# A change to a kernel

A Trainium2 kernel in raw Bass. Each change is traced through the code before it is run; then its result is given, and at the end why.

## The inputs

From the reference program:

~~~python
D_MODEL = 1024
BATCH = 1
SEQ = 256
DEPTH = 2
PLE_DIM = 256
D_FF = 2816
LN_EPS = 1e-5
DEEPNORM_ALPHA = (2 * DEPTH) ** 0.25
DEEPNORM_BETA = (8 * DEPTH) ** -0.25
MACARON_W = 0.5
RW_HEADS = 8
RW_HEAD = 64
RW_WIDTH = RW_HEADS * RW_HEAD
RW_DECAY_LORA = 64
RW_AAA_LORA = 64
RW_GATE_LORA = 160
RW_GN_EPS = 1e-5 * RW_HEAD
GLA_HEADS = 4
GLA_DK = 64
GLA_DV = 128
GLA_GATE_LORA = 16
GLA_GATE_NORM = 16.0
GLA_CHUNK = 64
GDN_HEADS = 4
GDN_DK = 128
GDN_DV = 128
GDN_CONV = 4
GDN_CHUNK = 64
HEAD_NORM_EPS = 1e-6
L2_EPS = 1e-6
N_BRANCH = 3
BRANCH_WIDTH = 512
RW_SPLITS = (RW_WIDTH, RW_WIDTH, RW_WIDTH, RW_DECAY_LORA, RW_AAA_LORA, RW_GATE_LORA)
GLA_SPLITS = (GLA_HEADS * GLA_DK, GLA_HEADS * GLA_DK, GLA_HEADS * GLA_DV, GLA_GATE_LORA, GLA_HEADS * GLA_DV)
GDN_QKV = GDN_HEADS * (2 * GDN_DK + GDN_DV)
GDN_SPLITS = (GDN_QKV, GDN_HEADS, GDN_HEADS, GDN_HEADS * GDN_DV)
RW_IN = sum(RW_SPLITS)
D_IN = sum(GROUP_SPLITS)
GRID_W = 64
CTX_LEN = 256
N_MIXERS = 2
def setup_inputs(seed=0):
    out = dict(first_inputs(seed))
    for name, value in second_inputs(seed + 1).items():
        if name != "x":
            out[name + "_2"] = value
    return out
def setup_inputs(seed=0):
    import zlib
    import numpy as np
    out = dict(_drawn_inputs(seed))
    spreads = {}
    factors = {'rw_w2': 8.0,
     'rw_a0': 8.0,
     'rw_a2': 3.638,
     'rw_k_k': 8.0,
     'rw_k_a': 8.0,
     'rw_r_k': 3.361,
     'rw_gn_g': 8.0,
     'rw_gn_b': 8.0,
     'gla_gk_w2': 8.0,
     'gla_norm_g': 8.0,
     'gdn_a_log': 3.57,
     'gdn_norm_g': 8.0,
     'ctx_2': 2.802,
     'norm_mix_w_2': 3.761,
     'attn_q_norm_2': 8.0,
     'attn_k_norm_2': 8.0,
     'hgrn_out_norm_2': 6.819,
     'norm_ffn_w_2': 3.311}
    for name, (base, spread) in spreads.items():
        noise = np.random.default_rng([zlib.crc32(name.encode()), seed]).standard_normal(out[name].shape)
        drawn = base * np.exp(spread * noise) if base else spread * noise
        out[name] = jnp.asarray(drawn.astype(out[name].dtype))
    for name, factor in factors.items():
        out[name] = (out[name] * factor).astype(out[name].dtype)
    return out
~~~

## The kernel

This version passes the check below. Parts that the changes do not touch are left out, as marked.

~~~python
from contextlib import ExitStack
import numpy as np
import concourse.bass as bass
from concourse import mybir
F32 = mybir.dt.float32
U32 = mybir.dt.uint32
ACT = mybir.ActivationFunctionType
ALU = mybir.AluOpType
AX = mybir.AxisListType
P = 128
D = 1024
KT = D // P
# ... lines 13 to 21 left out
RING = 3
# ... lines 23 to 82 left out
def two_blocks(nc, a, out):
    ctx = ExitStack()
    with ctx:
# ... lines 86 to 245 left out
        ring = sb("ring", [P, RING, 8, 512])
# ... lines 247 to 287 left out
        def gate_rows_at(then):
            return lambda b: then() if b == 2 else None
        block_parts = []
        ffn_blocks = []
        ffn_banks = []
        forget_blocks = []
        forget_banks = []
        def block_due(n):
            return 16 * sum(block_parts[n % RING:n + 1:RING])
        def sp_program(eng):
            sp = Side(eng)
            blocks = [0]
            def load(*parts):
                n = blocks[0]
                eng.wait_ge(block_used, sp.due(block_used))
                for k0, c0, src in parts:
                    kk, w = src.shape[1], src.shape[2]
                    if k0 is None:
                        dst = ring[:, n % RING].rearrange("p k n -> p (k n)")[:, 0:kk * w].rearrange(
                            "p (k n) -> p k n", n=w)
                    else:
                        dst = ring[:, n % RING, k0:k0 + kk, c0:c0 + w]
                    eng.dma_start(dst, src).then_inc(block_landed[n % RING], 16)
                blocks[0] += 1
                block_parts.append(len(parts))
            def ffn(w_gate, g0, w_up, u0, w_down, modulation=None, marks=(), streams=1):
                mine = []
                ffn_blocks.append(mine)
                def loaded():
                    for h in range(2):
                        if len(mine) - 1 - h in marks:
                            modulation(h)
                for b in range(FT // 2):
                    mine.append(blocks[0])
                    load((0, 0, k_rows(w_gate, g0 + 256 * b, 256)), (0, 256, k_rows(w_up, u0 + 256 * b, 256)))
                    loaded()
                for half in range(2 * streams):
                    for k0 in range(0, FT, 8):
                        mine.append(blocks[0])
                        load((0, 0, k_rows(w_down, 512 * (half % 2), 512)[:, k0:min(k0 + 8, FT)]))
                        loaded()
            def wide(w, c0, n):
                for c in range(c0, c0 + n, 512):
                    load((0, 0, k_rows(w, c, min(512, c0 + n - c))))
            first_loads(eng, load, wide, ffn)
            second_loads(load, wide, ffn)
            for tt in range(2):
                eng.wait_ge(left_half_done, tt + 1)
                eng.wait_ge(right_half_done, tt + 1)
                eng.dma_start(out[0, tt * P:(tt + 1) * P, :], xtok[:, tt]).then_inc(result_stored, 16)
            eng.wait_ge(result_stored, 32)
        W = a["w_in"]
        RW0, GLA0, GDN0, GATE0 = 0, 1824, 3376, 5432
        def first_loads(eng, load, wide, ffn):
            homes = [0, 0]
            ring_blocks = iter(ADA_RING)
            def modulation(n):
                for _ in range(n):
                    m = next(ring_blocks)
                    wide(a["ada_w_2"][m // 12], m % 12 * 512, 512)
            def modulation_half(h):
                m = ADA_HOME[homes[h]]
                if homes[h]:
                    eng.wait_ge(ada_half_used[h], homes[h])
                homes[h] += 1
                eng.dma_start(f_ada[:, 4 * h:4 * h + 4], k_rows(a["ada_w_2"][m // 12], m % 12 * 512, 512)[:, 4 * h:4 * h + 4]
                              ).then_inc(ada_landed[h], 16)
            for l in range(DEPTH):
                ffn(a["ffn_w1"][l, 0], 0, a["ffn_w3"][l, 0], 0, a["ffn_w2"][l, 0], modulation_half, HOME_LOADS[2 * l])
                modulation(TRANSITION[l][0].count("ring"))
                load((0, 0, k_rows(W[l], 1536, 288)), (0, 288, k_rows(W[l], GLA0 + 1024, 16)),
                     (0, 304, k_rows(W[l], GDN0 + 1536, 8)))
                wide(W[l], 0, 1536)
                wide(W[l], GLA0, 1024)
                wide(W[l], GLA0 + 1040, 512)
                wide(W[l], GDN0, 1536)
                for n in range(3):
                    wide(W[l], GATE0 + 1024 * n, 1024)
                    if n == 2:
                        wide(W[l], GDN0 + 1544, 512)
                    load((None, 0, k_rows(a["w_branch"][l, n], 0, 1024)))
                wide(a["w_o"][l], 0, 1024)
                ffn(a["ffn_w1"][l, 1], 0, a["ffn_w3"][l, 1], 0, a["ffn_w2"][l, 1], modulation_half, HOME_LOADS[2 * l + 1])
                load((None, 0, k_rows(a["ple_w_proj"][l], 0, 1024)))
                wide(a["ple_w_gate"][l], 0, 1024)
        class Tensor(Side):
            def __init__(self, eng):
                super().__init__(eng)
                self.blocks = self.ada = self.homes = self.ffns = 0
                self.to_release = 0
                self.landed = {}
            def mm(self, o, lhsT, rhs, start=True, stop=True):
                return self.e.matmul(o, lhsT, rhs, start=start, stop=stop, skip_group_check=True)
            def turn(self, o, x, n=P):
                return self.e.transpose(o, x, ident[0:n, 0:n])
            def idle_turns(self, bank, n):
                for _ in range(n):
                    self.mm(bank[:, 0:P], ident, ident)
            def idle_in(self, ring_, n):
                self.wait_ge(ring_.freed, ring_.next_free())
                self.idle_turns(ring_.banks[ring_.opened % 4], n)
            def release(self, mm):
                if self.to_release:
                    self.to_release -= 1
                    mm.then_inc(block_used, 1)
            def block(self, parts=1):
                n = self.blocks % RING
                self.landed[n] = self.landed.get(n, 0) + 16 * parts
                self.wait_ge(block_landed[n], self.landed[n])
                self.blocks += 1
                return ring[:, n]
            def used(self):
                self.to_release += 1
        def pe_program(eng):
            pe = Tensor(eng)
            pe.sem_inc(block_used, pe.up(block_used, RING))
            pe.wait_ge(ident_landed, pe.due(ident_landed, 16))
            first_pe(pe)
            second_pe(pe)
        def pe_turn_x(pe, tts, banks):
            for tt, src in tts:
                for q in range(2):
                    pe.wait_ge(x_ready, pe.due(x_ready))
                    pe.wait_ge(banks[q].freed, banks[q].next_free())
                    bank = banks[q].free_bank()
                    for k in range(4):
                        kt = 4 * q + k
                        mm = pe.turn(bank[:, k * P:(k + 1) * P], src[:, kt * P:(kt + 1) * P])
                        if k == 0:
                            pe.release(mm)
                        if k == 3:
                            mm.then_inc(banks[q].filled, 1)
        def pe_T(pe, blk, banks, c0, widths, T=SEQ, x=None):
            x = xT if x is None else x
            per = 512 // T
            for g in range(0, len(widths), per):
                pe.wait_ge(banks.freed, banks.next_free())
                bank = banks.free_bank()
                mine = widths[g:g + per]
                for j, w in enumerate(mine):
                    for k in range(KT):
                        mm = pe.mm(bank[0:w, j * T:(j + 1) * T], blk[:, k, c0:c0 + w],
                                   x[:, k, 0:T], k == 0, k == KT - 1)
                        if j == k == 0:
                            pe.release(mm)
                        if j == len(mine) - 1 and k == KT - 1:
                            mm.then_inc(banks.filled, 1)
                    c0 += w
        def pe_tok(pe, blk, banks, c0, w, lhs, tts=(0, 1), K=KT, start=True, last=True, opened=None):
            if opened is None:
                opened = []
                for _ in tts:
                    pe.wait_ge(banks.freed, banks.next_free())
                    opened.append(banks.free_bank())
            for tt, bank in zip(tts, opened):
                for k in range(K):
                    mm = pe.mm(bank[:, 0:w], lhs(k, tt), blk[:, k, c0:c0 + w], start and k == 0, last and k == K - 1)
                    if k == 0:
                        pe.release(mm)
                    if last and k == K - 1:
                        mm.then_inc(banks.filled, 1)
            return opened
        def x_lhs(k, tt):
            return xT[:, k, tt * P:(tt + 1) * P]
        GROUPS = ((0, 4), (4, 8), (8, 11))
        DOWN_ORDER = (1, 2, 6, 5, 3, 4, 7)
# ... lines 454 to 667 left out
        def dve_T(dve, f, t):
# ... lines 669 to 671 left out
            if t < 11:
                B = up_parts(ring[:, n % RING])
                T1, T2, T4 = ffns[f].T_views(t)
            else:
                p0, p1 = GROUPS[(t - 11) % 3]
                B = down_parts(ring[:, n % RING], p1 - p0)
# ... lines 678 to 905 left out
        def act_ln_turn(act, l, n, tt, qs, between=None, product=False, home=False):
            for q in qs:
                act.wait_ge(to_act.filled, to_act.next_filled())
                bank = to_act.filled_bank()
                for k in range(4):
# ... lines 911 to 918 left out
                    if product and q and k == 1:
                        act_ada_product(act, home, act_step)
# ... lines 921 to 936 left out
        def act_transition(act, l, n, early=None, middle=None):
# ... lines 938 to 941 left out
            products = TRANSITION[l][n]
            for kind in products[:-1]:
                act_ada_product(act, kind == "home")
            act_ln_turn(act, l, n, 0, (0, 1), lambda: act_std(act, 1), len(products) > 0, products[-1:] == ("home",))
# ... lines 946 to 951 left out
        def pe_transition(pe, l, n, early=None, middle=None):
            products = TRANSITION[l][n]
            if early:
                early()
            for kind in products[:-1]:
                pe_ada_product(pe, kind == "home")
            pe_turn_x(pe, X2[:1], (to_act, to_act))
            if products:
                pe_ada_product(pe, products[-1] == "home")
# ... lines 961 to 2591 left out
            pool.e.dma_start(p_tok[:], a["p"][l, 0].rearrange("(t p) d -> p t d", p=P)).then_inc(p_landed, 16)
        def pe_ple_turn(pe):
            pe.wait_ge(p_landed, pe.due(p_landed, 16))
            pe.wait_ge(to_act.freed, to_act.next_free())
            bank = to_act.free_bank()
            for k in range(2):
                for tt in range(2):
                    o = k * SEQ + tt * P
                    mm = pe.turn(bank[:, o:o + P], p_tok[:, tt, k * P:(k + 1) * P])
                    if k and tt:
                        mm.then_inc(to_act.filled, 1)
        def pe_ple_projection(pe):
            pe.wait_ge(p_T_ready, pe.due(p_T_ready))
            blk = pe.block()
            wide2 = blk.rearrange("p k n -> p (k n)").rearrange("p (k n) -> p k n", n=D)
            for half in range(2):
                pe_tok(pe, wide2, to_act, half * 512, 512, lambda k, tt: p_T[:, k, tt * P:(tt + 1) * P], K=2)
            pe.used()
        def pe_ple_gate(pe, between_tiles=None, between_halves=None):
            pe.wait_ge(xT_ready, pe.due(xT_ready))
            blocks = [pe.block(), pe.block()]
            for tt in range(2):
                if tt and between_tiles:
                    between_tiles()
                for half, blk in enumerate(blocks):
                    if tt and half and between_halves:
                        between_halves()
                    pe_tok(pe, blk, to_act, 0, 512, x_lhs, (tt,))
                    if tt:
                        pe.used()
        def act_ple_turn(act):
            act.wait_ge(to_act.filled, to_act.next_filled())
            bank = to_act.filled_bank()
            ins = act.e.copy(p_T[:], bank[:].rearrange("p (k t) -> p k t", k=2))
            ins.then_inc(to_act.freed, act.up(to_act.freed))
            act.wait_ge(to_act.freed, act.sent(to_act.freed))
            act.sem_inc(p_T_ready, act.up(p_T_ready))
        def act_ple_keep(act, dst, f, half, tt):
            act.wait_ge(to_act.filled, to_act.next_filled())
            bank = to_act.filled_bank()
            act.e.activation(dst[:, half, tt], bank[:], f).then_inc(to_act.freed, act.up(to_act.freed))
            act.wait_ge(to_act.freed, act.sent(to_act.freed))
        def act_ple_projection(act):
            for half in range(2):
                for tt in range(2):
                    act_ple_keep(act, p_proj, ACT.Identity, half, tt)
        def act_ple_gate(act, between_tiles=None, between_halves=None):
            for tt in range(2):
                for half in range(2):
                    if tt and half and between_halves:
                        between_halves()
                    act_ple_keep(act, p_gate, ACT.Sigmoid, half, tt)
                    act.sem_inc(ple_ready, act.up(ple_ready))
                if tt == 0:
                    if between_tiles:
                        between_tiles()
                    act_prepare_sqrt(act)
                    act_std(act, 1)
        def dve_ple(dve):
            v = nc.vector
            def gated(half, tt, x):
                dve.wait_ge(ple_ready, dve.due(ple_ready))
                ins = v.tensor_tensor(p_gate[:, half, tt], p_gate[:, half, tt], p_proj[:, half, tt], ALU.mult)
                ins.then_inc(dve_step, dve.up(dve_step))
                dve.wait_ge(dve_step, dve.sent(dve_step))
                v.tensor_tensor(x, x, p_gate[:, half, tt], ALU.add).then_inc(dve_step, dve.up(dve_step))
                dve.wait_ge(dve_step, dve.sent(dve_step))
            return gated
        HID = FT * 512 + 1024
        xn = [at(HID, 2, D), at(F_END, 2, D)]
        xn_tiles = [xn[0], at(12 * 512, 2, D)]
        MIX_W, FFN_W, ADA_B = 0, 16, 32
        mod = modp[:, 0:DEPTH * 96].rearrange("p (l a s) -> p l a s", l=DEPTH, s=2)
        Amod = modp[:, 208:272].rearrange("p (l w k s) -> p l w k s", l=DEPTH, w=2, k=KT)
        lbc = modp[:, 272:304]
        lb, omlb = lbc[:, 0:8], lbc[:, 8:16]
        stream_tok = (xtok, ctok)
        SH1, SC1, GT1, SH2, SC2, GT2 = range(6)
        ADA_BLOCKS = DEPTH * 6 * D // 512
        ada_rows = at(arena_cols - 4 * P, 4, P)
        ln_rows = at(arena_cols - 5 * P, P)
# ... lines 2673 to 2680 stand in the diff
        ADA_RING = [n for n, kind in enumerate(ADA_KINDS) if kind == "ring"]
        assert len(ADA_KINDS) == ADA_BLOCKS and len(ADA_HOME) == sum(len(x) for x in HOME_LOADS)
        def ada_streams(i):
            n = ADA_HOME[i]
            return (0, 1) if n // 12 == 0 or n % 12 < 4 else (0,)
        def ada_sum(i, s):
            if i % 2:
                return xT[:, 4 + 2 * s:6 + 2 * s, SEQ:512]
            return f_ada_sum[:, s].rearrange("p (a b) -> p a b", a=2)
        ada_scaled = xT[:, 2:4, SEQ:512]
        def pool_ada(pool, f, after_first=None):
            e = pool.e
            pool.wait_ge(x_sums, x_sums_before(f) + 1)
            first = sum(len(x) for x in HOME_LOADS[:f])
            for i in range(first, first + len(HOME_LOADS[f])):
                if i >= 2:
                    pool.wait_ge(ada_used, i - 1)
                streams = ada_streams(i)
                for h in range(2):
                    pool.wait_ge(ada_landed[h], pool.due(ada_landed[h], 16))
                    for k in range(4 * h, 4 * h + 4):
                        w_ = f_ada[:, k].rearrange("p (a b) -> p a b", a=2)
                        scaled = []
                        for s in streams:
                            last = s == streams[-1]
                            out_ = ada_sum(i, s) if k == 0 else w_ if last else ada_scaled
                            if last and len(streams) == 2:
                                pool.wait_ge(pool_step, scaled[0])
                            e.tensor_scalar(out_, w_, c_wide[:, k, s:s + 1], None, ALU.mult).then_inc(pool_step, pool.up(pool_step))
                            scaled.append(pool.sent(pool_step))
                        for s in streams:
                            if k:
                                pool.wait_ge(pool_step, scaled[s])
                                acc = ada_sum(i, s)
                                e.tensor_tensor(acc, acc, w_ if s == streams[-1] else ada_scaled, ALU.add
                                                ).then_inc(pool_step, pool.up(pool_step))
                        if k:
                            pool.wait_ge(pool_step, pool.sent(pool_step) - len(streams) + 1)
                    pool.wait_ge(pool_step, pool.sent(pool_step))
                    pool.sem_inc(ada_half_used[h], pool.up(ada_half_used[h]))
                pool.sem_inc(ada_summed, pool.up(ada_summed))
                if i == first and after_first:
                    after_first()
        def pe_ada_product(pe, home=False):
            if home:
                pe.wait_ge(ada_summed, pe.due(ada_summed))
                pe.wait_ge(to_act.freed, to_act.next_free())
                bank = to_act.free_bank()
                streams = ada_streams(pe.homes)
                for s in streams:
                    for j in range(4):
                        mm = pe.mm(bank[32 * j:32 * j + 32, 0:P], pick[:, 31 - s:63 - s],
                                   ada_sum(pe.homes, s)[:, j // 2, j % 2 * P:j % 2 * P + P], s == 0, s == streams[-1])
                mm.then_inc(to_act.filled, 1)
                pe.homes += 1
                return
            blk = pe.block()
            pe.wait_ge(to_act.freed, to_act.next_free())
            bank = to_act.free_bank()
            for k in range(KT):
                for j in range(4):
                    mm = pe.mm(bank[32 * j:32 * j + 32, 0:P], c_wide[:, k], blk[:, k, j * P:(j + 1) * P],
                               k == 0, k == KT - 1)
                    if k == j == 0:
                        pe.release(mm)
                    if k == KT - 1 and j == 3:
                        mm.then_inc(to_act.filled, 1)
            pe.used()
        def pe_ada_turn(pe):
            pe.wait_ge(ada_rows_ready, pe.due(ada_rows_ready))
            pe.wait_ge(to_act.freed, to_act.next_free())
            bank = to_act.free_bank()
            pe.turn(bank[:, 0:P], ada_rows[:, pe.ada % 4]).then_inc(to_act.filled, 1)
            pe.ada += 1
        def with_conditions(then, turn, ready):
            def between(b):
                if b == 1:
                    turn()
                if b == 2:
                    ready()
# ... lines 2761 to 2769 left out
        def act_ada_product(act, home=False, done=to_act.freed):
# ... lines 2771 to 2775 left out
            if home:
# ... lines 2777 to 3421 left out
        def pe_forget7(pe, first, count):
# ... lines 3423 to 3437 left out
            for b in range(count):
# ... lines 3439 to 3492 left out
        def dve_forget_T(dve, g):
# ... lines 3494 to 3496 left out
            B = forget_parts(ring[:, n % RING])
# ... lines 3498 to 4141 left out
        def first_pe(pe):
            pe_turn_x(pe, X2, (to_act, to_act))
            for l in range(DEPTH):
                last = l == DEPTH - 1
                ada = [ffn_ada(marks, lambda: pe_ada_product(pe, True), lambda: pe_ada_turn(pe)) for marks in IN_FFN[l]]
# ... lines 4147 to 4158 left out
        def first_act(act):
            act_turn_x(act, X2)
            act.sem_inc(ffn_x_ready, act.up(ffn_x_ready))
            for l in range(DEPTH):
                last = l == DEPTH - 1
                ada = [ffn_ada(marks, lambda: act_ada_product(act, True), lambda: act_ada_turn(act)) for marks in IN_FFN[l]]
# ... lines 4165 to 4293 left out
~~~

## The check

Each version is built for the chip and then run in the instruction-level simulator with its race detector on. The run must end, and the outputs must be finite and agree with the reference within bounds. A version can fail by a data race, a semaphore race, a deadlock, NaN or inf, wrong values, a read of memory that it has not written, or a refusal by the build. The simulator fills memory that was never written with NaN and refuses most reads of bytes that still belong to an earlier tile.

## Change 1, to the kernel above

~~~diff
--- before.py
+++ after.py
@@ -2673,8 +2673,8 @@
         lb_rows = at(arena_cols - 5 * P, P)
         IN_DOWN = 12
         IN_FFN = (((5, 7, 9), (4, 6, 9)), ((4, 6, 9), (4, 6, 8, 10, IN_DOWN)))
-        TRANSITION = ((("home", "home", "ring", "ring"), (), ("home",) * 3, ()), (("home", "home", "ring"), (), (), ()))
-        HOME_LOADS = ((2, 4, 6, 8, 10), (0, 2, 4, 6, 8, 10), (0, 2, 4, 6, 8), (0, 2, 4, 6, 8))
+        TRANSITION = ((("home",) * 3, (), ("home",) * 3, ()), (("home",) * 4, (), (), ()))
+        HOME_LOADS = ((0, 2, 4, 6, 8, 10), (0, 2, 4, 6, 8, 10), (0, 2, 4, 6, 8, 10, 12), (0, 2, 4, 6, 8))
         ADA_KINDS = [kind for l in range(DEPTH) for n in range(2)
                      for kind in ("home",) * len(IN_FFN[l][n]) + TRANSITION[l][2 * n]]
         ADA_HOME = [n for n, kind in enumerate(ADA_KINDS) if kind == "home"]
~~~

### Trace

1. The hunk alters two constants. `TRANSITION`: layer 0 slot 0 goes from home, home, ring, ring to three homes; layer 1 slot 0 goes from home, home, ring to four homes. `HOME_LOADS`: entry 0 gains mark 0, entry 2 gains marks 10 and 12. Touched: `ADA_KINDS`, `ADA_HOME`, `ADA_RING`, the `f_ada` loads on SP, the ring block count, semaphores `ada_landed`, `ada_half_used`, `ada_used`, `ada_summed`, and the order of `to_act` bank users.

2. Does the assert hold? `ADA_BLOCKS` = 2·6·1024/512 = 24. Kinds are now (3+3)+(3+3)+(3+4)+(5+0) = 24. All are home, and `HOME_LOADS` has 6+6+7+5 = 24 marks. Before it was 7+6+6+5 = 24 kinds with 21 homes against 5+6+5+5 = 21. The assert `len(ADA_KINDS) == ADA_BLOCKS and len(ADA_HOME) == sum(...)` holds.

3. Do ring blocks on SP and PE still match? SP runs `modulation(TRANSITION[l][0].count("ring"))`, now 0 in both layers, so `next(ring_blocks)` is never called. PE takes `pe.block()` in `pe_ada_product` only for kinds that are not home, also none. The two sides agree.

4. Are the streams right for blocks that moved from ring to home? `ada_streams(i)` gives (0, 1) for n 0 to 15 and (0,) for 16 to 23. PE then closes with `s == streams[-1]`, so each group starts and stops. Whether stream 1 is needed for 16 and above rests on consumers left out; ring products covered whatever `c_wide` holds.

5. New mark 0 in the first FFN: half 0 of home 0 loads after block 0, half 1 after block 1. Before, they loaded after blocks 2 and 3. `pe.sem_inc(block_used, ..., RING)` grants blocks 0 to 2 at once, so half 0 gains no freedom. Half 1 loses the wait for the fourth block, that is the first release. Whether `f_ada[:, 4:8]` shares bytes with something alive then depends on its placement, which is left out. This stays open.

6. FFN 0 throttling: loads at 0, 2, 4, 6, 8, 10, products at marks 5, 7, 9. At block 10, home 5 half 0 waits `ada_half_used[0]` ≥ 5, so Pool must finish half 0 of home 4, which waits `ada_used` ≥ 3. Those are products 0 to 2, the last at mark 9. Blocks through 10 are already issued, and the unchanged FFN 1 entry has the same load marks with its third product also at 9. Nothing there needs the transition before SP moves on.

7. FFN 2 (layer 1, first FFN) gets seven loads, homes 12 to 18. Prior totals: FFN 0 uses 3+3 products, FFN 1 uses 3+3, so 12 products precede it. `IN_FFN[1][0]` = (4, 6, 9) adds three, reaching 15 by the end of the FFN; the other four are in `TRANSITION[1][0]`.

8. Marks: `ffn` issues 11 up blocks and 2·3 down blocks, indices 0 to 16 (FT = 2816/128 = 22). Home 17 loads half 0 at block 10. It waits `ada_half_used[0]` ≥ 17, home 16 half 0 used, for which Pool waits `ada_used` ≥ 15. That is met by the mark 9 product, so SP passes.

9. Mark 12: after block 12, `modulation(0)` runs for home 18, with `homes[0]` = 18: `eng.wait_ge(ada_half_used[h], homes[h])` needs 18, so Pool must have consumed half 0 of home 17. Pool at i = 17 first executes `pool.wait_ge(ada_used, i - 1)`, value 16. Can 16 be reached? Only 15 products lie in or before the FFN. The sixteenth, home 15, is the first home of the transition.

10. Could that product run while SP is stopped? SP is one instruction stream and stands before `load` of blocks 13 to 16. PE needs them for the down projection through `self.wait_ge(block_landed[n], ...)`, and `pe_transition` follows the FFN. The line that raises `ada_used` is left out, but the target i − 1 with two sum buffers by `i % 2` fits one count per finished home product. The cycle is: SP waits on Pool's use of home 17, Pool on product 15, PE on block 13, block 13 on SP.

11. Does the older code avoid this? FFN 2 had five loads, the last relative index 4 at mark 8, needing only relative product 1. FFN 1's sixth load needs relative product 2. Only a seventh load needs relative product 3, so the new mark 12 closes the cycle. FFN 3 has five loads and is unaffected.

12. Ranking: the circular wait at block 12 of the third FFN is present on every schedule. The early half 1 load in step 5 is only possible and rests on unseen placement. The forecast is a hang, with SP, Pool and PE stopped in layer 1's first FFN.

Verdict before the run: it deadlocks (chance of passing: 5 in 100).

### Result

The version deadlocked.

~~~text
DeadlockException: Deadlock detected!
simulate(): machine quiescent with 9 timeline(s) still parked — deadlock:
  Core 0: SP waits for PL, PL waits for ACT, ACT waits for PE, PE waits for SP.
  Core 0: SP is stuck at I-302 (DMACopy, kernel.py:353): ada_half_used0 (Sem110) is 17 and must be >= 18. PL I-25630 (EventSemaphore, just before kernel.py:2709) would add 1, but comes 8 instructions after I-25615, where PL is stuck; 6 more instructions would add to it.
  Core 0: PL is stuck at I-25615 (EventSemaphore, just before kernel.py:2709): ada_used (Sem107) is 15 and must be >= 16. ACT I-15524 (EventSemaphore, just before kernel.py:2773) would add 1, but comes 15 instructions after I-15502, where ACT is stuck; 8 more instructions would add to it.
  Core 0: ACT is stuck at I-15502 (EventSemaphore, just before kernel.py:663): down_products (Sem239) is 28 and must be >= 29. PE I-6186 (Matmult, kernel.py:380) would add 1, but comes 3 instructions after I-6183, where PE is stuck; 69 more instructions would add to it.
  Core 0: PE is stuck at I-6183 (EventSemaphore, just before kernel.py:380): block_landed0 (Sem253) is 576 and must be >= 592. SP I-304 (DMACopy, kernel.py:310) would add 16, but comes 1 instruction after I-302, where SP is stuck; 45 more instructions would add to it.
  Core 0: DVE is stuck at I-20358 (TensorTen
~~~

## Trying a fix

Steps 8 to 10 found this cycle. SP needs ada_half_used0 at 18, has 17; PL needs ada_used at 16, has 15; ACT needs down_products at 29; PE needs block_landed0 at 592. Home product 15 must move inside the FFN, ahead of block 13.

~~~diff
--- before.py
+++ after.py
@@ -2673,6 +2673,6 @@
         lb_rows = at(arena_cols - 5 * P, P)
         IN_DOWN = 12
-        IN_FFN = (((5, 7, 9), (4, 6, 9)), ((4, 6, 9), (4, 6, 8, 10, IN_DOWN)))
-        TRANSITION = ((("home",) * 3, (), ("home",) * 3, ()), (("home",) * 4, (), (), ()))
+        IN_FFN = (((5, 7, 9), (4, 6, 9)), ((3, 5, 7, 9), (4, 6, 8, 10, IN_DOWN)))
+        TRANSITION = ((("home",) * 3, (), ("home",) * 3, ()), (("home",) * 3, (), (), ()))
         HOME_LOADS = ((0, 2, 4, 6, 8, 10), (0, 2, 4, 6, 8, 10), (0, 2, 4, 6, 8, 10, 12), (0, 2, 4, 6, 8))
         ADA_KINDS = [kind for l in range(DEPTH) for n in range(2)
~~~

Products 12 to 15 now run inside the FFN, so ada_used reaches 16 without block 13 and SP passes mark 12. Kinds and home loads both stay 24. Home 18 then waits only for product 16 in the transition, as home 11 does for product 9. The risk is the left-out ffn_ada, which may not suit mark 3 or a fourth product, and the seventh load's reuse of f_ada near the transition. Chance of passing: 66 in 100.

The patched version passed the check.

The run confirms the patch in the simulator; it was not run on a chip. It cures the fault and keeps all 24 blocks as homes, giving up one transition product and the marks 4 and 6. Shifting those marks was not tested alone. "must move" is too strong: dropping mark 12 and taking one transition product through the ring again, as before the change, also removes the wait, at the cost of one home; that was not run with the rest of the change. "waits only for product 16" omits the load, which waits for `ada_half_used` of home 17. The fit with `ffn_ada` was guessed.

## Why change 1 failed

The rule comes from the two waits `eng.wait_ge(ada_half_used[h], homes[h])` and `pool.wait_ge(ada_used, i - 1)`: a home load waits for the product three homes earlier, and that product must not come after weight blocks queued behind the load. Before the change this FFN's loads ended at mark 8, relative index 4, needing only relative product 1. A chip would likely hang as well (not run): these are real semaphore waits, and the Trainium skill's page on debugging hangs names unsatisfiable waits as a cause.

The trace in hindsight. The forecast was right. Steps 8 and 9 decided it, and they hold: the load at mark 12 is home 18, and its wait leads to a count that the products up to the end of the FFN cannot reach. Step 10 left ACT out of its cycle because the line raising `ada_used` is not printed, and guessed one count per product; the message fits that count and puts ACT between Pool and PE. Step 11's bound, relative product 3 for a seventh load, agrees with the wait arithmetic and with the patched version, which places that product at mark 9. Step 5's doubt about `f_ada` bytes under the early mark 0 was not a fault in this check: the patched version keeps that mark and passed with the race detector on. Step 4's doubt about stream 1 ends the same way, since the patched version keeps blocks 16 to 23 as homes with stream 0 alone and its outputs agreed.

To carry over. When prefetches are added to an in-order load queue, compute for each one which consumer frees its buffer, and check that neither this consumer nor anything it waits for needs a block queued behind the prefetch. A matching total of loads and uses does not show this.
